# A change to a kernel

A Trainium2 kernel in raw Bass. Each change is traced through the code before it is run; then its result is given, and at the end why.

## The inputs

From the reference program:

~~~python
D_MODEL = 1024
BATCH = 1
SEQ = 256
DEPTH = 2
CHUNK = 64
Q_BLOCK = 128
EPS = 1e-6
SB_HEAD_DIM = 64
SB_WIDTH = D_MODEL // 2
SB_HEADS = SB_WIDTH // SB_HEAD_DIM
CONV_WIDTH = D_MODEL // 2
CONV_KERNEL = 31
EVEN_IN = 3 * SB_WIDTH + 2 * CONV_WIDTH
EVEN_MIX = SB_WIDTH + CONV_WIDTH
DIFF_HEAD_DIM = 64
DIFF_HEADS = D_MODEL // (2 * DIFF_HEAD_DIM)
DIFF_V_DIM = 2 * DIFF_HEAD_DIM
DIFF_QK_WIDTH = DIFF_HEADS * 2 * DIFF_HEAD_DIM
ODD_IN = 2 * DIFF_QK_WIDTH + DIFF_HEADS * DIFF_V_DIM
ODD_MIX = DIFF_HEADS * DIFF_V_DIM
ALIBI_MAX_EXP = 8.0
N_GROUPS = 4
EXPERTS_PER_GROUP = 8
N_EXPERTS = N_GROUPS * EXPERTS_PER_GROUP
TOP_K = 2
D_EXPERT = D_MODEL // 2
MOE_BLOCK = 256
N_EVEN = (DEPTH + 1) // 2
N_ODD = DEPTH // 2
kernel_name = "hybrid_stickbreak_conformer_diffattn_hmoe"
~~~

The reference program's inputs, by name, type and shape:

~~~text
x: float32 [1, 256, 1024]
c: float32 [1, 1024]
w_ada: float32 [2, 1024, 6144]
b_ada: float32 [2, 6144]
mix_norm_g: float32 [2, 1024]
ffn_norm_g: float32 [2, 1024]
even_w_in: float32 [1, 1024, 2560]
conv_b_glu: float32 [1, 1024]
conv_dw: float32 [1, 31, 512]
conv_dw_b: float32 [1, 512]
conv_ln_g: float32 [1, 512]
conv_ln_b: float32 [1, 512]
even_w_out: float32 [1, 1024, 1024]
odd_w_in: float32 [1, 1024, 3072]
qk_norm_q: float32 [1, 64]
qk_norm_k: float32 [1, 64]
lambda_q1: float32 [1, 64]
lambda_k1: float32 [1, 64]
lambda_q2: float32 [1, 64]
lambda_k2: float32 [1, 64]
diff_sub_g: float32 [1, 128]
odd_w_out: float32 [1, 1024, 1024]
moe_w_group: float32 [2, 1024, 4]
moe_b_group: float32 [2, 4]
moe_w_router: float32 [2, 1024, 32]
moe_b_router: float32 [2, 32]
moe_w_gate: float32 [2, 32, 1024, 512]
moe_w_up: float32 [2, 32, 1024, 512]
moe_w_down: float32 [2, 32, 512, 1024]
~~~

## The kernel

This version passes the check below. Parts that the changes do not touch are left out, as marked.

~~~python
import math
from contextlib import ExitStack
import concourse.bass as bass
from concourse import mybir
P = 128
F32 = mybir.dt.float32
BF16 = mybir.dt.bfloat16
I32 = mybir.dt.int32
U32 = mybir.dt.uint32
ALU = mybir.AluOpType
ACT = mybir.ActivationFunctionType
AX = mybir.AxisListType
# ... lines 13 to 17 left out
def build_trunk(nc, x, c, w_ada, b_ada, mix_norm_g, ffn_norm_g, even_w_in, conv_b_glu, conv_dw, conv_dw_b,
# ... lines 19 to 21 left out
    _, S, D = x.shape
    TB = S // P
    KD = D // P
    TAPS, CONV = conv_dw.shape[1:]
    CB = CONV // P
# ... lines 27 to 51 left out
    with ctx:
# ... lines 53 to 57 left out
        X = sb("x_tokens", [P, TB, D])
        HT = sb("h_or_mix_T", [P, KD, S])
# ... lines 60 to 62 left out
        SHIFT = sb("shift", [P, 4, KD])
        SCALE = sb("scale", [P, 4, KD])
# ... lines 65 to 71 left out
        BEFORE = sb("before", [P, P], BF16)
# ... lines 73 to 84 left out
        STAT = sb("norm_stat", [P, 6])
# ... lines 86 to 114 left out
        XN = part_of(4096, TB, KD, P)
# ... lines 116 to 118 left out
        CIN = part_of(3072, CB, S + PAD)
# ... lines 120 to 141 left out
        PICK = part_of(8960, KD, 32)
        XT = HT[:, :, :].rearrange("p k s -> p (k s)").rearrange("p (a k q) -> p a k q", a=2, k=KD)
# ... lines 144 to 155 left out
        PS = ctx.enter_context(nc.psum_tensor("psum", [P, 8, 512], F32))
# ... lines 157 to 186 left out
        ada_ready = sem("ada_ready")
# ... lines 188 to 190 left out
        xn_ready = sem("xn_ready")
        xn_turned = sem("xn_turned")
        h_dve = sem("h_dve")
        h_act = sem("h_act")
# ... lines 195 to 287 left out
        JOIN_BANK = {5: 4, 8: 7, 11: 5}
# ... lines 289 to 305 left out
        EVEN_COLS = (slice(3 * ATTN, 3 * ATTN + 2 * CONV), slice(2 * ATTN, 3 * ATTN), slice(0, 2 * ATTN))
# ... lines 307 to 338 left out
        def turned_banks(stage, t):
            if stage == 0:
                return ((0, 6), (2, 7))[t]
            if (stage, t) == (1, 0):
                return 2, 7
            return (0, 1) if (t == 0) == (stage == 0) else (2, 3)
# ... lines 345 to 368 left out
        def overflow_loads(sp, L):
# ... lines 370 to 372 left out
            with sp.If(count > SLOT):
                with sp.Fori(0, ROUNDS) as r:
                    with sp.Fori(0, NE) as q:
# ... lines 376 to 378 left out
                        for w, src in enumerate((gate_src, up_src, down_src)):
                            sp.dma_start(expert_slab(w), src[L, :, bass.ds(q, 1), :].rearrange("p e n -> p (e n)")).then_inc(m["slabs"], 16)
                sp.wait_ge(m["added"], 4 * NE * ROUNDS)
        @block.sync
        def _(sp):
            def load_fixed(n, kind, arg, free=None, rest_free=None):
                if kind == "ada":
                    src = ada_src[arg // 6, :, :, (arg % 6) * D:(arg % 6 + 1) * D]
                    dst = wide(n)
                elif kind == "odd_in":
                    src, dst = odd_in_src[:, :, 1024 * arg:1024 * (arg + 1)], wide(n)
                else:
                    src, dst = out_srcs[kind], wide(n)
# ... lines 392 to 394 left out
                sp.dma_start(dst[:, 0:first], src[:, 0:first]).then_inc(slab_in[SPOT[n]], 16)
                if rest_free is not None:
                    sp.wait_ge(*rest_free)
                sp.dma_start(dst[:, first:KD], src[:, first:KD]).then_inc(rest_in[SPOT[n]], 16)
            def load_half(n, half):
                kind, arg = head_slabs[n][:2]
                if kind == "ada":
                    cols = slice(half * HALF, (half + 1) * HALF)
                    src, dst = ada_src[0, :, :, arg * D + cols.start:arg * D + cols.stop], wide(n)[:, :, cols]
                else:
                    cols = EVEN_COLS[arg]
                    src = even_in_src[half, :, :, cols]
                    dst = wide(n, cols.stop - cols.start)[:, half * KD // 2:(half + 1) * KD // 2]
                    if (arg, half) == (0, 0):
                        sp.dma_start(dst[:, :, 0:CONV], src[:, :, 0:CONV]).then_inc(value_cols_in, 16)
                        dst, src = dst[:, :, CONV:2 * CONV], src[:, :, CONV:2 * CONV]
                sp.dma_start(dst, src).then_inc((slab_in, rest_in)[half][SPOT[n]], 16)
            LAST = 6 * EP - 2
            def load_unit(L, k, half, quad):
                n = MOE0[L] + k
                src = (gate_src, up_src, down_src)[k % 6 // 2]
                sp.dma_start(region(n, half).rearrange("p (e n) -> p e n", e=1),
                             src[L, :, bass.ds(quad * WIDE + (k % 2 * 2 + half), 1), :]).then_inc(filled(n, half), 16)
# ... lines 418 to 427 left out
            def load_last_down(L):
# ... lines 429 to 434 left out
                for row, cols, arrived in ((2, slice(0, HALF), last_cols_in), (3, slice(0, HALF), last_cols_in),
                                           (2, slice(HALF, D), filled(n + 1, 0)), (3, slice(HALF, MOST), filled(n + 1, 1)),
                                           (3, slice(MOST, D), end_cols_in)):
# ... lines 438 to 440 left out
            def load_experts(L):
                def load_first(k, half):
                    if k < 2:
                        load_quarter(L, k, half)
                    elif k < 4:
# ... lines 446 to 458 left out
                if L == 0:
                    for experts, freed in ((slice(0, 2), (z_ready, NPAIR)), (slice(2, 3), (pv_done, NPAIR)),
                                           (slice(3, 4), (conv_out, 1))):
# ... lines 462 to 505 left out
            sp.dma_start(X[:, :, :], x[0].rearrange("(t p) d -> p t d", p=P)).then_inc(x_in, 16)
# ... lines 507 to 530 left out
            for u in range(4):
                h, t = divmod(u, 2)
                sp.wait_ge(x_added, 2 * ADDS - 4 + u + 1)
                sp.dma_start(out[0, t * P:(t + 1) * P, h * HALF:(h + 1) * HALF],
                             X[:, t, h * HALF:(h + 1) * HALF]).then_inc(out_stored, 16)
# ... lines 536 to 593 left out
        def _(act):
# ... lines 595 to 600 left out
            def load_vectors(pairs, arrived):
                with nc.allow_non_contiguous_dma(reason="small vectors"):
                    for dst, src in pairs:
                        act.dma_start(dst, src).then_inc(arrived, 16)
# ... lines 605 to 622 left out
            a.activation(CCOL[:, 1, :], CCOL[:, 1, :], ACT.Exp, scale=-1.0).then_inc(cond_exp, 1)
            def norm_statistics(stage, t):
                if stage:
                    act.wait_ge(x_added, ADDS - 1 + t)
                link(a.activation(XN[:, t, :, :].rearrange("p k q -> p (k q)"), X[:, t, :], ACT.Square,
                                  accum_out=STAT[:, t:t + 1]))
                link(a.activation(STAT[:, 2 + t:3 + t], STAT[:, t:t + 1], ACT.Ln, scale=1.0 / D, bias=EPSC[:, 0:1]))
                a.activation(STAT[:, 2 + t:3 + t], STAT[:, 2 + t:3 + t], ACT.Exp, scale=-0.5).then_inc(norm_stat, 1)
            def halves_statistics():
                for u in range(4):
                    h, t = divmod(u, 2)
                    act.wait_ge(x_added, ADDS - 4 + u + 1)
                    link(a.activation(XN[:, t, 4 * h:4 * h + 4, :].rearrange("p k q -> p (k q)"), X[:, t, h * HALF:(h + 1) * HALF],
                                      ACT.Square, scale=D ** -0.5, accum_out=STAT[:, 4 * (1 - h) + t:4 * (1 - h) + t + 1]))
                    if h == 0:
                        link(a.activation(STAT[:, 4 + t:5 + t], STAT[:, 4 + t:5 + t], ACT.Identity, bias=EPSC[:, 0:1]))
                    else:
                        link(a.activation(STAT[:, 2 + t:3 + t], STAT[:, t:t + 1], ACT.Ln, scale=1.0, bias=STAT[:, 4 + t:5 + t]))
                        a.activation(STAT[:, 2 + t:3 + t], STAT[:, 2 + t:3 + t], ACT.Exp, scale=-0.5).then_inc(norm_stat, 1)
            def mixed_squares(L, t):
                for h in range(2):
                    act.wait_ge(x_mixed, 4 * L + 2 * t + h + 1)
                    link(a.activation(XN[:, t, 4 * h:4 * h + 4, :].rearrange("p k q -> p (k q)"), X[:, t, h * HALF:(h + 1) * HALF],
                                      ACT.Square, scale=D ** -0.5, accum_out=STAT[:, 4 * (1 - h) + t:4 * (1 - h) + t + 1]))
                    if h == 0:
                        link(a.activation(STAT[:, 4 + t:5 + t], STAT[:, 4 + t:5 + t], ACT.Identity, bias=EPSC[:, 0:1]))
            def mixed_rstd(t):
                link(a.activation(STAT[:, 2 + t:3 + t], STAT[:, t:t + 1], ACT.Ln, scale=1.0, bias=STAT[:, 4 + t:5 + t]))
                a.activation(STAT[:, 2 + t:3 + t], STAT[:, 2 + t:3 + t], ACT.Exp, scale=-0.5).then_inc(norm_stat, 1)
            def take_turned(stage, t):
# ... lines 653 to 658 stand in the diff
                bank = turned_banks(stage, t)[1]
                for k in range(KD // 2, KD):
                    ins = a.activation(HT[:, k, t * P:(t + 1) * P], PS[:, bank, (k % 4) * P:(k % 4 + 1) * P], ACT.Identity,
                                       scale=SCALE[:, stage, k:k + 1], bias=SHIFT[:, stage, k:k + 1])
                ins.then_inc(h_act, 1)
            def copy_partials(n):
                act.wait_ge(ada_summed, sums_by(n))
                a.copy(PART[:, PART_SLOT[n], :], PS[:, ADA_BANK[n], 0:256]).then_inc(ada_copied, 1)
            act.wait_ge(x_in, 16)
            act.wait_ge(consts_ready, 1)
# ... lines 669 to 673 left out
            for t in range(TB):
                modulate(0, t)
# ... lines 676 to 687 left out
            def take_projection(u):
# ... lines 689 to 691 left out
                elif u < 14:
# ... lines 693 to 702 left out
            def sigmoid(t, done):
                link(a.activation(t, t, ACT.Exp, scale=-1.0))
                link(a.activation(t, t, ACT.Ln, bias=1.0))
                a.activation(t, t, ACT.Exp, scale=-1.0).then_inc(done, 1)
# ... lines 707 to 714 left out
            def soft_logs(i):
# ... lines 716 to 721 left out
                link(a.activation(v, v, ACT.Exp, scale=-1.0))
                a.activation(v, v, ACT.Ln, bias=1.0).then_inc(softlog, 1)
            def take_heads(i):
                act.wait_ge(pv_done, i + 1)
                a.copy(HT[:, i, :], PS[:, 7, 0:S]).then_inc(heads_out, 1)
# ... lines 727 to 746 left out
            link(a.activation(RSTD[:, :], PS[:, 6, S:2 * S], ACT.Ln, scale=1.0 / CONV, bias=EPSC[:, 0:1]))
            a.activation(RSTD[:, :], RSTD[:, :], ACT.Exp, scale=-0.5).then_inc(conv_rstd, 1)
            act.wait_ge(conv_floor, 1)
            sigmoid(CSQ[:, :, :], conv_exp)
            def moe(L):
# ... lines 752 to 758 left out
                for t in range(TB):
                    act.wait_ge(norm_stat, 2 * stage + t + 1)
                    a.activation(XN[:, t, :, :], X[:, t, :].rearrange("p (q k) -> p k q", k=KD), ACT.Identity,
                                 scale=STAT[:, 2 + t:3 + t]).then_inc(xn_ready, 1)
# ... lines 763 to 765 left out
                for t in range(TB):
                    a.activation(RT[:, 8 + 2 * t:10 + 2 * t, :].rearrange("p a b -> p (a b)")[:, 0:NG],
                                 GL8[:, t, 0:NG], ACT.Exp, bias=RT[:, 0, t:t + 1],
# ... lines 769 to 773 left out
                def spread(count, buf):
                    act.wait_ge(gathered, count * 2)
                    for k in range(KD // 2, KD):
                        a.activation(XT[:, buf, k, :], PS[:, 2 + k // 4, (k % 4) * P:(k % 4 + 1) * P], ACT.Identity,
                                     scale=SCALE[:, stage, k:k + 1], bias=SHIFT[:, stage, k:k + 1]).then_inc(xt_act, 1)
                for n, part in enumerate(FIRST_ORDER):
                    act.wait_ge(first_gathered, 8 * L + 2 * n + 2)
                    k = 2 * part + 1
                    a.activation(XT[:, 0, k, :], PS[:, 3, 0:P], ACT.Identity,
                                 scale=SCALE[:, stage, k:k + 1], bias=SHIFT[:, stage, k:k + 1]).then_inc(xt_act, 1)
                a.preload_act_table_set("exp_and_others")
                def quad(i, j, last=False):
                    n = i * UNROLL + (EP * L + j)
                    act.wait_ge(gate_done, n + 1)
                    a.activation(TH[:, :], PS[:, 0, :], ACT.Tanh, scale=0.5).then_inc(tanh_done, 1)
# ... lines 789 to 800 left out
                act.wait_ge(count_ready, L + 1)
                count = act.value_load(CNTI[0:1, 0:1], min_val=0, max_val=S)
                with act.If(count > SLOT):
                    with act.Fori(0, NE * ROUNDS) as step:
                        act.wait_ge(m["gate"], step + 1)
                        a.activation(TH[:, :], PS[:, 0, :], ACT.Tanh, scale=0.5).then_inc(m["tanh"], 1)
                        act.wait_ge(m["turned"], step + 1)
                        a.copy(SWT[:, 0, :, :].rearrange("p t s -> p (t s)"), PS[:, 5, 0:TB * P]).then_inc(m["copied"], 1)
                        a.copy(HIDT[:, :, :].rearrange("p k s -> p (k s)"), PS[:, 4, :]).then_inc(m["copied"], 1)
                    act.wait_ge(m["added"], 4 * NE * ROUNDS)
            moe(0)
# ... lines 812 to 819 stand in the diff
                    for t in range(TB):
                        v = SCo[:, h % 2, cc, t * P:(1 + 2 * t) * P]
                        k = 2 * cc + t
                        ins = a.activation(v, v, ACT.Exp, bias=STo[:, h % 2, 4 + k:5 + k], accum_out=STo[:, h % 2, 8 + k:9 + k])
                        ins.then_inc(scores_exp, 1)
            act.wait_ge(lam_sum, 1)
            a.activation(LAM[:, 2:4], LAM[:, 0:2], ACT.Exp).then_inc(lam_exp, 1)
            def take_values(n):
                act.wait_ge(proj_done, 18 + 16 + n + 1)
                half, t = divmod(n, 2)
                a.copy(Vo[:, t, half * HALF:(half + 1) * HALF], PS[:, 6 if n != 1 else 7, :]).then_inc(v_out, 1)
            for u in range(18):
# ... lines 832 to 842 left out
                if u % 2 == 0 and u:
# ... lines 844 to 848 left out
                    link(a.activation(rstd, PS[:, 4:6, 0:S], ACT.Ln, scale=1.0 / HD, bias=EPSC[:, 0:1]))
                    a.activation(rstd, rstd, ACT.Exp, scale=-0.5).then_inc(qk_rstd, 1)
# ... lines 851 to 854 left out
            def out_rstd(h):
# ... lines 856 to 858 left out
                link(a.activation(RSo[:, :], PS[:, 7, 0:S], ACT.Ln, scale=1.0 / P, bias=EPSC[:, 0:1]))
                a.activation(RSo[:, :], RSo[:, :], ACT.Exp, scale=-0.5).then_inc(o_rstd, 1)
# ... lines 861 to 874 left out
        def _(dve):
# ... lines 876 to 888 left out
            def take_modulation(n):
                L, j = divmod(n, 6)
                st = 2 * L + j // 3
                if j % 3 < 2:
                    if n in COPIED:
                        dve.wait_ge(ada_copied, copies_by(n))
                        sums, picked = PART[:, PART_SLOT[n], :], PART[:, 0, :].rearrange("p (k q) -> p k q", k=KD)
                    else:
                        if n in WEIGHTED:
                            dve.wait_ge(rows_summed, WEIGHTED.index(n) + 1)
                        else:
                            dve.wait_ge(ada_summed, sums_by(n))
                        sums, picked = PS[:, ADA_BANK[n], 0:256], PICK
                    link(v.tensor_tensor(picked.rearrange("p k q -> p q k"), sums.rearrange("p (q k) -> p q k", k=KD),
                                         OWN[:, :].unsqueeze(2).broadcast_to([P, 32, KD]), ALU.mult))
                    link(v.tensor_reduce((SHIFT, SCALE)[j % 3][:, st, :], picked, AX.X, ALU.add))
                if j in (0, 3):
                    v.tensor_tensor(SHIFT[:, st, :], SHIFT[:, st, :], BADA[:, n, :], ALU.add).then_inc(ada_ready, 1)
                elif j in (1, 4):
                    link(v.tensor_tensor(SCALE[:, st, :], SCALE[:, st, :], BADA[:, n, :], ALU.add))
                    v.scalar_tensor_tensor(out=SCALE[:, st, :], in0=SCALE[:, st, :], scalar=1.0, in1=GAIN[:, st, :],
                                           op0=ALU.add, op1=ALU.mult).then_inc(ada_ready, 1)
                else:
                    if n in WEIGHTED:
                        dve.wait_ge(rows_summed, WEIGHTED.index(n) + 1)
                    else:
                        dve.wait_ge(ada_joined, {5: 1}[n])
                    row = GATE[:, j // 3, :]
                    if L == 0:
                        dve.wait_ge(vectors_in, 16 * N_VECTORS)
                    else:
                        dve.wait_ge(gate_bias_in, 32)
                    link(v.tensor_tensor(row[:, 0:HALF], PS[:, 6, :], row[:, 0:HALF], ALU.add))
                    v.tensor_tensor(row[:, HALF:D], PS[:, JOIN_BANK[n], :], row[:, HALF:D], ALU.add).then_inc(ada_ready, 1)
# ... lines 923 to 929 stand in the diff
                v.tensor_scalar(dst, src, STAT[:, 2 + t:3 + t], None, ALU.mult).then_inc(xn_ready, 1)
            def take_half(n, half):
                if half:
                    dve.wait_ge(ada_summed, sums_by(n))
                else:
                    dve.wait_ge(half_summed, n + 1)
                ks = slice(half * KD // 2, (half + 1) * KD // 2)
                picked, dst = PICK[:, 0:KD // 2, :], (SHIFT, SCALE)[n][:, 0, ks]
                link(v.tensor_tensor(picked.rearrange("p k q -> p q k"),
                                     PS[:, ADA_BANK[n], half * P:(half + 1) * P].rearrange("p (q k) -> p q k", k=KD // 2),
                                     OWN[:, :].unsqueeze(2).broadcast_to([P, 32, KD // 2]), ALU.mult))
                link(v.tensor_reduce(dst, picked, AX.X, ALU.add))
                ins = v.tensor_tensor(dst, dst, BADA[:, n, ks], ALU.add)
                if n:
                    link(ins)
                    ins = v.scalar_tensor_tensor(out=dst, in0=dst, scalar=1.0, in1=GAIN[:, 0, ks], op0=ALU.add, op1=ALU.mult)
                if half:
                    ins.then_inc(ada_ready, 1)
                else:
                    link(ins)
            def modulate(stage, t):
                if stage:
                    dve.wait_ge(ada_ready, 3 * stage + 2)
                dve.wait_ge(xn_turned, 4 * stage + 2 * t + 1)
                bank = turned_banks(stage, t)[0]
                for k in range(KD // 2):
# ... lines 956 to 961 stand in the diff
                    u = 2 * t + h
                    dve.wait_ge(wout_done, 4 * L + u + 1)
                    y = PS[:, mixed_banks[L][u], :]
                    link(v.tensor_tensor(y, y, GATE[:, 0, h * HALF:(h + 1) * HALF], ALU.mult))
                    xs = X[:, t, h * HALF:(h + 1) * HALF]
                    v.tensor_tensor(xs, y, xs, ALU.add).then_inc(x_mixed, 1)
            dve.wait_ge(consts_ready, 1)
            v.tensor_reduce(OWN[:, :], IDENT[:, :].rearrange("p (g q) -> p q g", g=4), AX.X, ALU.add)
            for t in range(TB):
                normalise(0, t)
# ... lines 972 to 977 left out
            for t in range(TB):
                modulate(0, t)
# ... lines 980 to 982 left out
            for dst, first in ((BADA[:, 3:5, :], 0), (GAIN[:, 1:2, :], 2), (BADA[:, 6:8, :], 3), (BADA[:, 9:11, :], 5),
                               (GAIN[:, 2:4, :], 7)):
                v.tensor_copy(dst, turned[:, first:first + dst.shape[1], :])
# ... lines 986 to 1004 left out
            def conv_taps(lo, hi):
                for j in range(lo, hi):
                    for b in range(CB):
                        src = CIN[:, b, j:j + S]
                        tap = CV1[:, j * CB + b:j * CB + b + 1]
                        if j == 0:
                            ins = v.tensor_scalar(CACC[:, b, :], src, tap, CV2[:, 8 + b:9 + b], ALU.mult, ALU.add)
                        else:
                            dve.wait_ge(conv_done, CB * (j - 1) + b + 1)
                            ins = v.scalar_tensor_tensor(out=CACC[:, b, :], in0=src, scalar=tap, in1=CACC[:, b, :],
# ... lines 1015 to 1028 left out
            def add_blocks(tile):
                v.tensor_reduce(RSTD[:, :], tile.rearrange("p b s -> p s b"), AX.X, ALU.add).then_inc(conv_added, 1)
# ... lines 1031 to 1035 left out
            v.tensor_tensor(GATE[:, 0, :], GROW, GATE[:, 0, :], ALU.add).then_inc(ada_ready, 1)
# ... lines 1037 to 1042 left out
            take_modulation(3)
# ... lines 1044 to 1055 left out
            take_modulation(4)
# ... lines 1057 to 1068 left out
            for b in range(CB):
                ins = v.scalar_tensor_tensor(out=HT[:, NPAIR + b, :], in0=CACC[:, b, :],
# ... lines 1071 to 1079 left out
            for n in range(2):
                link(v.tensor_tensor(LAMV[:, 2 * n, :], LAMV[:, 2 * n, :], LAMV[:, 2 * n + 1, :], ALU.mult))
                ins = v.tensor_reduce(LAM[:, n:n + 1], LAMV[:, 2 * n, :], AX.X, ALU.add)
# ... lines 1083 to 1094 left out
            def moe(L):
                stage = 2 * L + 1
                for t in range(TB):
                    add_mixed(L, t, range(2) if t == 0 else range(1, 2))
                    if t == 0:
                        dve.wait_ge(router_packed, 2)
                        dve.wait_ge(ada_ready, 3 * stage + 2)
                        v.tensor_tensor(WRS[:, :, :], WR[:, L, :, :], SCALE[:, stage, :].unsqueeze(2).broadcast_to([P, KD, NL]),
                                        ALU.mult).then_inc(router_ready, 1)
                        add_mixed(L, 1, range(1))
                    dve.wait_ge(xn_turned, 4 * stage + 2 * t + 1)
                    v.tensor_copy(HT[:, 0:KD // 2, t * P:(t + 1) * P],
                                  PS[:, turned_banks(stage, t)[0], :].rearrange("p (k q) -> p k q", q=P)).then_inc(h_dve, 1)
# ... lines 1108 to 1113 left out
                for t in range(TB):
                    ins = v.scalar_tensor_tensor(out=LGS[:, t, :], in0=PS[:, 7, t * NL:(t + 1) * NL], scalar=STAT[:, 2 + t:3 + t],
# ... lines 1116 to 1148 left out
                link(v.tensor_reduce(RANK.rearrange("p t s -> p s t"), ONEHOT[:, 0:2, :, :], AX.X, ALU.add))
# ... lines 1150 to 1159 left out
                def spread(count, buf):
                    dve.wait_ge(gathered, count * 2 - 1)
                    for k in range(KD // 2):
                        v.tensor_scalar(XT[:, buf, k, :], PS[:, 2 + k // 4, (k % 4) * P:(k % 4 + 1) * P],
                                        SCALE[:, stage, k:k + 1], SHIFT[:, stage, k:k + 1],
                                        ALU.mult, ALU.add).then_inc(xt_dve, 1)
                def add_combined(done, units=range(4)):
                    for u in units:
                        h, t = divmod(u, 2)
                        dve.wait_ge(combined, done + u + 1)
                        xs = X[:, t, h * HALF:(h + 1) * HALF]
# ... lines 1171 to 1175 left out
                link(v.tensor_reduce(CNT[:, :], PS[:, 0, 0:NE], AX.X, ALU.max))
                v.tensor_copy(CNTI[:, :], CNT[:, :]).then_inc(count_ready, 1)
                def scale_gathered(n):
                    dve.wait_ge(first_gathered, 8 * L + 2 * n + 1)
                    k = 2 * FIRST_ORDER[n]
                    v.tensor_scalar(XT[:, 0, k, :], PS[:, 2, 0:P], SCALE[:, stage, k:k + 1], SHIFT[:, stage, k:k + 1],
# ... lines 1182 to 1191 left out
                take_modulation(6 * L + 5)
                dve.wait_ge(ada_ready, 6 * (L + 1))
                if L == 0:
                    take_modulation(6)
                    take_modulation(7)
# ... lines 1197 to 1231 left out
                def finish_columns(n):
                    done = 4 * (EP + 1) * L + 4 * EP
                    def scale_cols(bank, cols):
                        return v.tensor_tensor(YS[:, cols], PS[:, bank, 0:cols.stop - cols.start], GATE[:, 1, cols], ALU.mult)
                    def add_cols(t, bank, cols):
                        xs = X[:, t, cols]
                        return v.tensor_tensor(xs, PS[:, bank + t, 0:cols.stop - cols.start], xs, ALU.add)
                    most, end = slice(HALF, MOST), slice(MOST, D)
                    dve.wait_ge(down_done, n * 2 + 1)
                    scale_cols(6, slice(0, HALF)).then_inc(y_ready, 1)
# ... lines 1242 to 1261 left out
                with dve.If(count > SLOT):
                    v.tensor_scalar(RANK[:, :, :], RANK[:, :, :], float(SLOT2 - SLOT), None, ALU.add).then_inc(m["dve"], 1)
                    with dve.Fori(0, ROUNDS) as r:
# ... lines 1265 to 1272 left out
                        with dve.Fori(0, NE) as q:
# ... lines 1274 to 1291 left out
                            for k in range(KD):
                                ins = v.tensor_scalar(XT[:, 0, k, :], PS[:, 2 + k // 4, (k % 4) * P:(k % 4 + 1) * P],
                                                      SCALE[:, stage, k:k + 1], SHIFT[:, stage, k:k + 1], ALU.mult, ALU.add)
# ... lines 1295 to 1303 left out
                                                   op0=ALU.mult, op1=ALU.mult).then_inc(m["dve"], 1)
                            dve.wait_ge(m["down"], step * 2 + 2)
                            for h in range(2):
                                v.tensor_tensor(YS[:, h * HALF:(h + 1) * HALF], PS[:, 6 + h, :],
                                                GATE[:, 1, h * HALF:(h + 1) * HALF], ALU.mult).then_inc(m["dve"], 1)
                            for u in range(4):
                                t, h = divmod(u, 2)
                                dve.wait_ge(m["combined"], step * 4 + (u + 1))
                                xs = X[:, t, h * HALF:(h + 1) * HALF]
                                v.tensor_tensor(xs, PS[:, u, :], xs, ALU.add).then_inc(m["added"], 1)
                    dve.wait_ge(m["added"], 4 * NE * ROUNDS)
# ... lines 1315 to 1322 stand in the diff
            weighed = [0]
            def weigh(n, lo, hi):
                s = slab_index("ada", n)
                for k in range(lo, hi):
                    if k == 0:
                        dve.wait_ge(slab_in[SPOT[s]], landed(s, 0))
                        if n != 8:
                            dve.wait_ge(rows_summed, WEIGHTED.index(n))
                        ins = v.tensor_scalar(ROWS, wide(s)[:, k, :], CCOL[:, 1, k:k + 1], None, ALU.mult)
                    else:
                        if k == ADA_FIRST:
# ... lines 1334 to 1342 left out
                    elif k < KD - 1:
# ... lines 1344 to 1347 left out
            for u in range(16):
                dve.wait_ge(qk_rstd, u // 2 + 1)
                dst, gain = (QTo, CV2[:, 24:25]) if u < 8 else (KTo, CV2[:, 22:23])
                v.scalar_tensor_tensor(out=dst[:, u % 8, :], in0=PS[:, u % 4, 0:S], scalar=gain, in1=RSp[:, u // 2 % 2, u % 2, :],
# ... lines 1352 to 1354 left out
                if u == 13:
                    take_modulation(8)
                if u in (13, 15):
                    weigh(9, 2 * (u - 13), 2 * (u - 11))
            def biased(h):
# ... lines 1360 to 1363 left out
                for cc in range(2):
                    for t in range(TB):
                        at = slice(t * P, (1 + 2 * t) * P)
                        k = 2 * cc + t
                        ins = v.tensor_tensor_reduce(SCo[:, h % 2, cc, at], PS[:, cc, at], BIAS[:, h % 2, at],
                                                     1.0, LOWEST, ALU.add, ALU.max, STo[:, h % 2, k:k + 1])
                link(ins)
                v.tensor_scalar(STo[:, h % 2, 4:8], STo[:, h % 2, 0:4], -1.0, None, ALU.mult).then_inc(scores_max, 1)
            def head_out(h):
                dve.wait_ge(o_rstd, h + 1)
                if h == 0:
                    dve.wait_ge(first_tile_read, 1)
                v.scalar_tensor_tensor(out=HT[:, h, :], in0=PS[:, 3, 0:S], scalar=CV2[:, 23:24], in1=RSo[:, :],
                                       op0=ALU.mult, op1=ALU.mult).then_inc(o_out, 1)
            biased(0)
# ... lines 1379 to 1385 stand in the diff
                link(v.reciprocal(st[:, 12:16], st[:, 8:12]))
                v.tensor_scalar(st[:, 16:18], st[:, 14:16], LAM[:, 5:6], None, ALU.mult)
                if h >= 1:
                    dve.wait_ge(diff_turned, h)
                for t in range(TB):
                    at = slice(t * P, (1 + 2 * t) * P)
                    ins = v.tensor_scalar(SCo[:, h % 2, 0, at], SCo[:, h % 2, 0, at], st[:, 12 + t:13 + t], None, ALU.mult)
                link(ins)
                for t in range(TB):
# ... lines 1395 to 1408 stand in the diff
        @block.tensor
        def _(pe):
            def mm(out_, lhsT, rhs, first, last, **kw):
                return pe.matmul(out_, lhsT, rhs, start=first, stop=last, **kw)
            def keep_warm(bank, n):
                for _ in range(n):
                    mm(PS[:, bank, 0:P], IDENT[:, :], IDENT[:, :], True, True, skip_group_check=True)
            def slab_ready(n):
                pe.wait_ge(slab_in[SPOT[n]], landed(n, 0))
            def rest_ready(n):
                pe.wait_ge(rest_in[SPOT[n]], landed(n, 1))
            def modulation_sums(n, lo=0, hi=KD):
                s = slab_index("ada", n)
                if lo == 0:
# ... lines 1423 to 1425 left out
                    elif n > 1:
                        pe.wait_ge(ada_ready, {2: 1, 6: 2, 7: 3, 4: 4}[n])
# ... lines 1428 to 1435 left out
                elif hi == KD // 2:
                    ins.then_inc(ada_half, 1)
            def norm_columns(n):
                pe.wait_ge(norm_in[n], 16 * (2, 6)[n])
                bank, at, row, r = ((1, 0, NROW0, 6), (3, S, NROW1, 9))[n]
                tiles = (KD // 2, KD)[n]
                cols = row.rearrange("p (q k) -> p k q", k=tiles)
                for k in range(tiles):
                    ins = pe.transpose(PS[:, bank, at + r * k:at + r * (k + 1)], cols[0:r, k, :], IDENT[0:r, 0:r])
# ... lines 1445 to 1468 left out
            def gate_join(n):
                pe.wait_ge(ada_copied, copies_by(n))
                for g in range(4):
                    bank, at = (6, JOIN_BANK[n])[g // 2], 256 * (g % 2)
                    ins = mm(PS[:, bank, at:at + 256], IDENT[:, 32 * g:32 * g + 1].broadcast_to([P, P]), PART[:, PART_SLOT[n], :],
                             True, True, skip_group_check=True)
                ins.then_inc(ada_joined, 1)
            def small_columns():
                pe.wait_ge(rows_in, 16 * N_ROWS)
                pe.transpose(PS[:, 3, 0:TAPS * CB], CROW[0:TAPS * CB, 0, :], IDENT[0:TAPS * CB, 0:TAPS * CB]).then_inc(rows_turned, 1)
                pe.transpose(PS[:, 3, P:P + 23], CROW[0:23, 1, :], IDENT[0:23, 0:23]).then_inc(rows_turned, 1)
            def turn_xn(stage, t):
                if stage % 2:
# ... lines 1482 to 1490 stand in the diff
            def h_in_place(stage, blocks):
                pe.wait_ge(h_dve, 2 * stage + blocks)
                pe.wait_ge(h_act, 2 * stage + blocks)
            def project_T(bank, w, cols, first_of=None, tiles=range(KD)):
                for k in tiles:
                    if first_of is not None and k == KD // 2:
                        rest_ready(first_of)
                    ins = mm(PS[:, bank, 0:S], w[:, k, cols:cols + P], HT[:, k, :], k == 0, k == KD - 1,
                             skip_group_check=True)
                return ins
            def project(bank, w, cols, t, first_of=None):
                for k in range(KD):
                    if first_of is not None and k == KD // 2:
                        rest_ready(first_of)
                    ins = mm(PS[:, bank, :], HT[:, k, t * P:(t + 1) * P], w[:, k, cols:cols + HALF], k == 0, k == KD - 1)
                return ins
            mixed = {}
            def mix_out(L, u, blocks):
                t, h = divmod(u, 2)
                slab = slab_index(("even_out", "odd_out")[L], 0)
                if (L, 0) not in mixed:
                    slab_ready(slab)
                    rest_ready(slab)
                    pe.wait_ge(ada_ready, (3, 10)[L])
                if (L, u) == (1, 2) and (L, u) not in mixed:
                    pe.wait_ge(ada_ready, 11)
                done = mixed.setdefault((L, u), set())
                for k in blocks:
                    ins = mm(PS[:, mixed_banks[L][u], :], HT[:, k, t * P:(t + 1) * P], wide(slab)[:, k, h * HALF:(h + 1) * HALF],
# ... lines 1520 to 1534 left out
            def project_glu(units, half):
                for u in units:
                    bank, at = u % CB, u // CB * S
# ... lines 1538 to 1543 left out
                    for tokens in (slice(0, P), slice(P, S)) if u == 0 else (slice(0, S),):
                        pe.wait_ge((h_dve, h_act)[half], tokens.stop // P)
                        for k in range(half * KD // 2, (half + 1) * KD // 2):
                            ins = mm(PS[:, bank, at + tokens.start:at + tokens.stop], wide(glu)[:, k, u * P:(u + 1) * P],
                                     HT[:, k, tokens], k == 0 and at + tokens.start == 0, k == KD - 1, skip_group_check=True)
# ... lines 1549 to 1578 left out
            def logits(i):
# ... lines 1580 to 1583 left out
                for h in range(2):
                    r = slice(h * HD, (h + 1) * HD)
# ... lines 1586 to 1597 left out
            def values(i):
# ... lines 1599 to 1601 left out
                for h in range(2):
                    cols = slice(i * P + h * HD, i * P + (h + 1) * HD)
# ... lines 1604 to 1634 left out
            pe.wait_ge(ada_ready, 5)
# ... lines 1636 to 1648 left out
            def moe(L):
# ... lines 1650 to 1657 left out
                def shift_row(tiles):
                    for k in tiles:
                        for e in range(2):
                            ins = mm(PS[e * HD:(e + 1) * HD, 6, 0:NL], SHIFT[:, stage, k:k + 1].broadcast_to([P, HD]),
# ... lines 1662 to 1664 left out
                for t in range(TB):
# ... lines 1666 to 1671 left out
                    h_in_place(stage, t + 1)
                    for k in range(KD):
                        for e in range(2):
                            at = t * P + e * HD
                            ins = mm(PS[e * HD:(e + 1) * HD, 7, t * NL:(t + 1) * NL], HT[:, k, at:at + HD],
# ... lines 1677 to 1693 left out
                def gather(buf, done):
                    for k in range(KD):
                        for t in range(TB):
                            ins = mm(PS[:, 2 + k // 4, (k % 4) * P:(k % 4 + 1) * P], XN[:, t, k, :], SG[:, buf, t, :],
# ... lines 1698 to 1723 left out
                def gather_part(part):
                    for k in (2 * part, 2 * part + 1):
                        for t in range(TB):
                            ins = mm(PS[:, 2 + k % 2, 0:P], XN[:, t, k, :], SG[:, 0, t, :], t == 0, t == TB - 1)
# ... lines 1728 to 1753 left out
                def narrow_last(slabs, later):
                    y, added = 2 * (EP + 1) * (L + 1), ADDS * (L + 1) - 4
                    def rows(row, w, bank, cols):
                        for e in range(WIDE):
                            ins = mm(PS[e * SLOT:(e + 1) * SLOT, bank, 0:cols.stop - cols.start],
# ... lines 1759 to 1765 left out
                    left, most, end = slice(0, HALF), slice(HALF, MOST), slice(MOST, D)
                    for half in range(2):
                        pe.wait_ge(filled(slabs[0], half), later + landed(slabs[0], half))
                    for row in range(2):
                        for bank, cols in ((6, left), (7, most), (END_BANK, end)):
                            ins = rows(row, of_pair(row), bank, cols)
# ... lines 1772 to 1793 left out
                def combine_cols(t, bank, cols):
                    return mm(PS[:, bank + t, 0:cols.stop - cols.start], SWT[:, (UNROLL + 1) % 2, t, :], YS[:, cols],
                              True, True, skip_group_check=True)
                def widen_one(bank, w, xt, done):
                    for k in range(KD):
                        ins = mm(PS[:, bank, :], xt[:, k, :], w[:, k * F:(k + 1) * F], k == 0, k == KD - 1)
# ... lines 1800 to 1811 left out
                        ins = pe.transpose(PS[:, 4, k * P:(k + 1) * P], HID[:, k, :], IDENT[:, :])
                    return ins
                def combine(buf, done, y, units=range(4)):
                    for u in units:
                        h, t = divmod(u, 2)
                        if u == 2:
                            pe.wait_ge(y_ready, y)
                        if u >= 2:
                            pe.wait_ge(x_added, done + u - 1)
                        mm(PS[:, 4 + t, :], SWT[:, buf, t, :], YS[:, h * HALF:(h + 1) * HALF], True, True).then_inc(combined, 1)
                if L == 0:
# ... lines 1823 to 1829 stand in the diff
                    adds = i * (4 * UNROLL) + (ADDS * L + 1 + 4 * j)
                    def slabs(matrix):
                        return [MOE0[L] + 6 * j + 2 * matrix + half for half in range(2)]
                    later = i * (16 * GROUP)
                    if first:
                        widen_first(slabs(0), XT[:, j % 2], 4 * EP * L)
                    else:
                        pe.wait_ge(xt_dve, i * (4 * UNROLL) + 4 * (EP * L + j + 1))
                        pe.wait_ge(xt_act, i * (4 * UNROLL) + 4 * (EP * L + j + 1))
                        widen(0, slabs(0), later, XT[:, j % 2], gate_done)
# ... lines 1840 to 1844 left out
                    pe.wait_ge(ada_ready, 6 * (L + 1))
# ... lines 1846 to 1887 left out
                            pe.wait_ge(m["copied"], step * 2 + 2)
                            for h in range(2):
                                narrow_one(expert_slab(2), h, m["down"])
                            pe.wait_ge(m["dve"], st + 12)
                            for u in range(4):
                                t, h = divmod(u, 2)
                                mm(PS[:, u, :], SWT[:, 0, t, :], YS[:, h * HALF:(h + 1) * HALF],
                                   True, True).then_inc(m["combined"], 1)
                    pe.wait_ge(m["added"], 4 * NE * ROUNDS)
            moe(0)
# ... lines 1898 to 1904 stand in the diff
                    pe.wait_ge(qk_rstd, w)
                lower, upper = slice(0, HD), slice(HD, P)
                for u, rows, to in ((0, lower, lower), (0, upper, upper), (1, upper, lower), (1, lower, upper)):
                    ins = mm(PS[to, 4 + u, 0:S], ONES[rows, 0:HD], SQp[rows, w % 2, u, :], True, True, skip_group_check=True)
                ins.then_inc(qk_mean, 1)
            def scores(h):
                if h == 0:
                    pe.wait_ge(qk_out, 16)
                if h:
                    pe.wait_ge(scores_max, h)
                for t in range(TB):
                    for cc in range(2):
                        r = slice(cc * HD, (cc + 1) * HD)
# ... lines 1918 to 1920 left out
            def project_values(n, tiles):
                s = slab_index("odd_in", 2)
                half, t = divmod(n, 2)
                if n == 0:
                    slab_ready(s)
                    rest_ready(s)
                    pe.wait_ge(ada_ready, 9)
                if n > 1 and tiles[0] == 0:
                    pe.wait_ge(v_out, (1, 3)[n - 2])
                for k in tiles:
                    ins = mm(PS[:, 6 if n != 1 else 7, :], HT[:, k, t * P:(t + 1) * P], wide(s)[:, k, half * HALF:(half + 1) * HALF],
# ... lines 1932 to 1935 left out
                    ins.then_inc(proj_done, 1)
            FORE, AFT = range(KD // 2), range(KD // 2, KD)
            for u in range(16):
                s = slab_index("odd_in", 0 if u < 8 else 1)
                if u in (0, 8):
                    slab_ready(s)
                if u >= 4:
                    pe.wait_ge(qk_out, u - 3)
                first_of = s if u == 8 else None
                if u == 14:
# ... lines 1946 to 1955 stand in the diff
                    ins = project_T(u % 4, wide(s), (u % 8) * P, first_of)
                ins.then_inc(proj_done, 1)
                if u % 2 == 0 and u:
                    head_sums(u // 2 - 1)
            project_values(0, FORE)
            head_sums(7)
            project_values(0, AFT)
            project_values(1, FORE)
            scores(0)
            project_values(1, AFT)
# ... lines 1966 to 2040 left out
~~~

## The check

Each version is built for the chip and then run in the instruction-level simulator with its race detector on. The run must end, and the outputs must be finite and agree with the reference within bounds. A version can fail by a data race, a semaphore race, a deadlock, NaN or inf, wrong values, a read of memory that it has not written, or a refusal by the build. The simulator fills memory that was never written with NaN and refuses most reads of bytes that still belong to an earlier tile.

## Change 1, to the kernel above

~~~diff
--- before.py
+++ after.py
@@ -653,6 +653,13 @@
                 act.wait_ge(xn_turned, 4 * stage + 2 * t + 2)
                 bank = turned_banks(stage, t)[1]
                 a.copy(HT[:, KD // 2:KD, t * P:(t + 1) * P], PS[:, bank, :].rearrange("p (k q) -> p k q", q=P)).then_inc(h_act, 1)
+            def modulate_columns(t, ks):
+                act.wait_ge(xn_turned, 4 * 2 + 2 * t + 1 + ks[0] // 4)
+                bank = turned_banks(2, t)[ks[0] // 4]
+                for k in ks:
+                    ins = a.activation(HT[:, k, t * P:(t + 1) * P], PS[:, bank, (k % 4) * P:(k % 4 + 1) * P], ACT.Identity,
+                                       scale=SCALE[:, 2, k:k + 1], bias=SHIFT[:, 2, k:k + 1])
+                return ins
             def modulate(stage, t):
                 act.wait_ge(ada_ready, 3 * stage + 2)
                 act.wait_ge(xn_turned, 4 * stage + 2 * t + 2)
@@ -812,8 +819,9 @@
             a.preload_act_table_set("natural_log_exp_and_others")
             halves_statistics()
             act.dma_start(GATE[:, 1, :], b_ada[1, 5 * D:6 * D].partition_broadcast(P)).then_inc(gate_bias_in, 16)
-            for t in range(TB):
-                modulate(2, t)
+            act.wait_ge(ada_ready, 3 * 2 + 2)
+            for half in range(2):
+                modulate_columns(0, range(4 * half, 4 * half + 4)).then_inc(h_act, 1)
             def exps(h):
                 act.wait_ge(scores_max, h + 1)
                 for cc in range(2):
@@ -923,7 +931,11 @@
             def normalise(stage, t):
                 dve.wait_ge(norm_stat, 2 * stage + t + 1)
                 if stage:
-                    src, dst = X[:, t, :].rearrange("p (q k) -> p k q", k=KD), XN[:, t, :, :]
+                    for half in range(2):
+                        ks = slice(half * KD // 2, (half + 1) * KD // 2)
+                        v.tensor_scalar(XN[:, t, ks, :], X[:, t, :].rearrange("p (q k) -> p k q", k=KD)[:, ks], STAT[:, 2 + t:3 + t],
+                                        None, ALU.mult).then_inc(xn_ready, 1)
+                    return
                 else:
                     src = X[:, t, :].rearrange("p (h q k) -> p h k q", h=2, k=KD // 2)
                     dst = XN[:, t, :, :].rearrange("p (h k) q -> p h k q", h=2)
@@ -956,6 +968,13 @@
                     ins = v.tensor_scalar(HT[:, k, t * P:(t + 1) * P], PS[:, bank, k * P:(k + 1) * P], SCALE[:, stage, k:k + 1],
                                           SHIFT[:, stage, k:k + 1], ALU.mult, ALU.add)
                 ins.then_inc(h_dve, 1)
+            def modulate_columns(t, ks):
+                dve.wait_ge(xn_turned, 4 * 2 + 2 * t + 1 + ks[0] // 4)
+                bank = turned_banks(2, t)[ks[0] // 4]
+                for k in ks:
+                    ins = v.tensor_scalar(HT[:, k, t * P:(t + 1) * P], PS[:, bank, (k % 4) * P:(k % 4 + 1) * P],
+                                          SCALE[:, 2, k:k + 1], SHIFT[:, 2, k:k + 1], ALU.mult, ALU.add)
+                return ins
             def add_mixed(L, t, halves=range(2)):
                 dve.wait_ge(ada_ready, 9 if L else 3)
                 for h in halves:
@@ -1315,8 +1334,9 @@
             moe(0)
             for t in range(TB):
                 normalise(2, t)
-            for t in range(TB):
-                modulate(2, t)
+            dve.wait_ge(ada_ready, 3 * 2 + 2)
+            for half in range(2):
+                modulate_columns(1, range(4 * half, 4 * half + 4)).then_inc(h_dve, 1)
             dve.wait_ge(lam_exp, 1)
             link(v.tensor_tensor(LAM[:, 4:5], LAM[:, 3:4], LAM[:, 2:3], ALU.subtract))
             link(v.tensor_scalar(LAM[:, 5:6], LAM[:, 4:5], -LAM0, None, ALU.add))
@@ -1379,7 +1399,7 @@
             biased(1)
             take_modulation(9)
             behind_head = {0: (10, 0, 2), 1: (10, 2, 4), 2: (10, 4, 6), 3: (10, 6, 8),
-                           5: (11, 0, 1), 6: (11, 1, 3), 7: (11, 3, 4)}
+                           6: (11, 0, 2), 7: (11, 2, 4)}
             for h in range(NH):
                 dve.wait_ge(scores_exp, 4 * (h + 1))
                 st = STo[:, h % 2, :]
@@ -1395,14 +1415,14 @@
                     at = slice(t * P, (1 + 2 * t) * P)
                     v.scalar_tensor_tensor(out=PRo[:, at], in0=SCo[:, h % 2, 1, at], scalar=st[:, 16 + t:17 + t],
                                            in1=SCo[:, h % 2, 0, at], op0=ALU.mult, op1=ALU.add).then_inc(diff_ready, 1)
+                if h == 5:
+                    take_modulation(10)
                 if h in behind_head:
                     weigh(*behind_head[h])
                 if h + 2 < NH:
                     biased(h + 2)
                 if h:
                     head_out(h - 1)
-                if h == 4:
-                    take_modulation(10)
             weigh(11, KD // 2, KD)
             head_out(NH - 1)
             moe(1)
@@ -1482,9 +1502,12 @@
                     pe.wait_ge(x_mixed, 4 * (stage // 2) + 2 * t + 2)
                     src = X[:, t, :].rearrange("p (q k) -> p k q", k=KD)
                 else:
-                    pe.wait_ge(xn_ready, 2 * stage + t + 1)
                     src = XN[:, t]
                 for b, bank in enumerate(turned_banks(stage, t)):
+                    if stage == 2:
+                        pe.wait_ge(xn_ready, 2 * stage + 2 * t + b + 1)
+                    elif stage == 0 and b == 0:
+                        pe.wait_ge(xn_ready, t + 1)
                     for k in range(4):
                         ins = pe.transpose(PS[:, bank, k * P:(k + 1) * P], src[:, 4 * b + k, :], IDENT[:, :])
                     ins.then_inc(xn_turned, 1)
@@ -1823,7 +1846,7 @@
                     gate_join(5)
                 else:
                     keep_warm(1, 9)
-                pe.wait_ge(xn_ready, 2 * stage + 2)
+                pe.wait_ge(xn_ready, 2 * stage + 2 + 2 * L)
                 pe.wait_ge(slots_built, 2 * (EP * L + 1))
                 def quad(i, j, first=False, last=False):
                     n = i * UNROLL + (EP * L + j)
@@ -1898,7 +1921,8 @@
             keep_warm(6, 8)
             for t in range(TB):
                 turn_xn(2, t)
-            pe.wait_ge(h_dve, 2 * 2 + TB)
+            pe.wait_ge(h_dve, 2 * 2 + 1)
+            pe.wait_ge(h_act, 2 * 2 + 1)
             def head_sums(w):
                 pe.wait_ge(qk_squared, 2 * w + 2)
                 if w:
@@ -1946,10 +1970,9 @@
                     add_rows(8)
                 if u == 0:
                     for w in (0, 2, 1, 3):
-                        if w == 1:
-                            pe.wait_ge(h_act, 2 * 2 + TB)
                         project_T(w, wide(s), w * P, None, range(KD // 2))
                     rest_ready(s)
+                    h_in_place(2, TB)
                 if u < 4:
                     ins = project_T(u, wide(s), u * P, None, range(KD // 2, KD))
                 else:
~~~

### Trace

1. The hunks in order:
   - act gains `modulate_columns(t, ks)`: waits on `xn_turned`, reads `turned_banks(2, t)`, writes `HT`.
   - act stage 2: tile 0 in two halves, each incrementing `h_act`.
   - dve `normalise`, stage 2: two half writes of `XN`, two `xn_ready` increments per tile.
   - dve gains its own `modulate_columns`.
   - dve stage 2: tile 1 in two halves, each incrementing `h_dve`.
   - `behind_head`: slab 11 in two pieces, at heads 6 and 7.
   - `take_modulation(10)` goes from the end of head 4 to head 5, before `weigh`.
   - `turn_xn`: its `xn_ready` wait goes inside the bank loop.
   - tensor `moe`: `xn_ready` wait becomes `2 * stage + 2 + 2 * L`.
   - tensor, before projection: waits for `h_dve` 5 and `h_act` 5 instead of `h_dve` 6.
   - tensor `u == 0`: the `h_act` wait at `w == 1` goes; `h_in_place(2, TB)` comes after the four half projections.

2. Does the `xn_ready` count still match its waits? Stage 0 gives 1 and 2; act's stage 1 gives 3 and 4; stage 2 now gives 5, 6, 7, 8; stage 3 gives 9 and 10. `turn_xn(2, t)` waits `2 * stage + 2 * t + b + 1`: (0,0) 5, (0,1) 6, (1,0) 7, (1,1) 8. Stage 0 waits `t + 1` at `b == 0`. In `moe`, L=0 gives 2+2+0 = 4, and L=1 gives 6+2+2 = 10. All visible waits agree.

3. Do the halves of `normalise` cover what each transpose group reads? `ks` is 0..3 then 4..7, and group `b` reads `src[:, 4 * b + k, :]`, k = 0..3. The source has shape [128, 4, 128] after `[:, ks]`, as does `XN[:, t, ks, :]`. Act's square scratch in the same `XN` precedes the write: `norm_stat` 5 comes after both squares of tile 0 and 6 after both of tile 1. The operands are in SBUF with a [P, 1] scalar, which VectorE takes. This closes.

4. The banks for stage 2: `return (0, 1) if (t == 0) == (stage == 0) else (2, 3)`. For t=0 the test is True == False, so (2, 3); for t=1 it is False == False, so (0, 1). Act therefore reads bank 2, then bank 3. Dve reads bank 0, then bank 1. Each reads all 512 columns of a bank, in four pieces of 128.

5. The waits of the new columns: `4 * 2 + 2 * t + 1 + ks[0] // 4`. Act waits 9 for bank 2 and 10 for bank 3; dve waits 11 for bank 0 and 12 for bank 1. Two earlier stages gave 8 and each transpose group adds one, so bank 2 is 9, bank 3 is 10, bank 0 is 11 and bank 1 is 12. Every read follows its transposes. `ada_ready` 8 is awaited on both engines beforehand, which covers `SHIFT` and `SCALE`.

6. Can the wider area of `HT` that act and dve now write collide with `XT`, which aliases it? Act now writes columns 0..127 of every k, including k 0..3, which is `XT` buffer 0. Act's statistics wait for `x_added` up to its last value of the layer, and those adds need the combines, which need the last expert products that read `XT`. Dve makes those adds itself. The order holds.

7. The increments of `h_act` and `h_dve`: before stage 2 each stands at 4. Value 5 now means half 0 (k 0..3) of the engine's own tile; 6 means half 1 as well. The total per stage is still 2, so stage 3 keeps its counts.

8. Data for the first half projections: `project_T(w, wide(s), w * P, None, range(KD // 2))` reads `HT[:, k, :]`, k 0..3, all 256 tokens. Tile 0 of these needs `h_act` 5, tile 1 needs `h_dve` 5. Both are awaited. For the moving data this is enough.

9. Where do those projections write? `mm(PS[:, bank, 0:S], ...)` with bank = w, in the order 0, 2, 1, 3. Is each bank free? Bank 0: dve's reads end at `h_dve` 5, awaited. Bank 2: act's reads end at `h_act` 5, awaited. Bank 1, w=1: dve's reads of bank 1 are half 1 of tile 1, which end at `h_dve` 6. Bank 3, w=3: act's reads end at `h_act` 6.

10. Is anything between able to order w=1 after `h_dve` 6? The loop body is now the bare `project_T` call. With `first_of` None, `project_T` contains no wait. The `qk_out` wait applies to `u >= 4` only. `rest_ready(s)` and `h_in_place(2, TB)` stand after the loop. `slab_ready(s)` before it waits for a DMA of weights; nothing printed makes that load follow `h_dve` 6. The old code waited for `h_act` 6 at w=1, and its banks 1 and 3 were exactly act's.

11. The trip by hand: dve finishes k=3 of tile 1 in bank 0 and raises `h_dve` to 5, then starts `tensor_scalar` on bank 1, columns 0..127. Tensor passes 5 and 5, runs four matmuls into bank 0 and four into bank 2, then the first matmul of w=1 with `start` true overwrites bank 1, columns 0..255, on all 128 partitions. Dve may be reading those columns for k=4 and k=5, or others of the same bank. The Trainium skill's PSUM page calls a TensorE write and a VectorE read in one bank and quadrant at once a collision that hardware does not arbitrate. Bank 3 against act has the same gap. Even without overlap in time, no semaphore orders the overwrite after the read.

12. The later hunks: `weigh(11, 0, 2)` and `weigh(11, 2, 4)` still cover k 0..3 before `weigh(11, KD // 2, KD)`. `take_modulation(10)` still precedes the first piece of slab 11. The tensor lines that place `add_rows(10)` and the waits for `ada_ready` 11 inside the head loop are left out, so a stall there cannot be judged. That code comes after the projection in any case.

13. Weighing: counts, halves and shapes agree, and no deadlock shows before the projection. The write of bank 1 against dve's read, and of bank 3 against act's, lacks any order on every schedule. A race detector should report it at the first of these half projections.

Verdict before the run: it fails with a data race (chance of passing: 4 in 100).

### Result

The version failed with a data race.

~~~text
PsumBankConflict: PSUM bank conflict (core 0): PE WRITE(psum) and the earlier DVE READ(psum) both use PSUM bank 1, partitions 0-31, and nothing orders them: the earlier instruction is DVE instruction #471 and engine PE is only synchronized with DVE instructions through #467.
Prior Instruction I-2344 : DVE TensorScalarPtr out=[dt.float32@h_or_mix_T_set+1920:[[2048, 128], [1, 128]]] in=[dt.float32@psum_set+896:[[4096, 128], [1, 128]], dt.float32@scale_set+23:[[32, 128], [1, 1]], dt.float32@shift_set+23:[[32, 128], [1, 1]]] op0=AluOpType.mult reverse0=False op1=AluOpType.add reverse1=False apply_transpose=False is_tensor_scalar_addr=False is_scalar_tensor_tensor=False is_tensor_tensor_scan=False negate_second_output=False  update:S[h_dve]++1
Current Instruction I-5029 :  PE Matmult out=[dt.float32@psum_set+512:[[4096, 128], [1, 256]]] in=[dt.float32@h_or_mix_T_set:[[2048, 128], [1, 256]], dt.float32@weight_ring_set+8320:[[32768, 128], [1, 128]]] start_tensor_calc=True stop_tensor_calc=False tile_size=(128, 128) tile_position=(0, 0) 
~~~

## Trying a fix

Steps 9 to 11 found it: PE I-5029 is the `start` matmul of `w == 1` into bank 1; DVE #471, I-2344, reads that bank for k = 7 and raises `h_dve` to 6, while PE knows DVE only through #467. Bank 3 lacks `h_act` 6 likewise.

~~~diff
--- before.py
+++ after.py
@@ -1971,4 +1971,8 @@
                 if u == 0:
                     for w in (0, 2, 1, 3):
+                        if w == 1:
+                            pe.wait_ge(h_dve, 2 * 2 + TB)
+                        if w == 3:
+                            pe.wait_ge(h_act, 2 * 2 + TB)
                         project_T(w, wide(s), w * P, None, range(KD // 2))
                     rest_ready(s)
~~~

`h_dve` 6 follows the last read of bank 1, and `h_act` 6 that of bank 3, so each overwrite is ordered. Both engines reach 6 after `xn_turned` 12 and 10, which earlier transposes supply, so no cycle arises. Banks 0 and 2 keep their waits for 5. The remaining risk is a hidden fault in the head loop, where `take_modulation(10)` moved and the matching tensor lines are left out. Chance of passing: 87 in 100.

The patched version passed the check.

The run confirms that waiting for `h_dve` 6 at w=1 and `h_act` 6 at w=3 satisfies the check; the patched version was not run on a chip. The patch cures the fault and keeps every part of the change. It gives up the overlap of w=1 with the end of dve's second half, and of w=3 with the end of act's. `h_in_place(2, TB)` after the loop now repeats both waits and orders nothing more. No run tested the later hunks alone.

## Why change 1 failed

The PSUM page gives the rule, bank and quadrant: a TensorE write and a VectorE read overlapping there at the same time raise an error, and the read mostly returns wrong data, so a run on a chip can end with that error and wrong values. Before the change, the tensor engine waited for `h_dve` 6 before the loop, when dve read banks 0 and 2, and for `h_act` 6 before the banks that act read.

The trace in hindsight. The forecast before the first run was right. Steps 9 to 11 decided it, and they hold. The bank 3 fault against act, also named, is not reported in the failing run; the patched version waits for `h_act` 6 there, so it lacks it. Its pass closes, in simulation, the doubt of step 12 about a stall in the head loop, whose lines are left out. Step 6 rested partly on left-out lines for the expert products reading `XT`; the pass agrees with its conclusion.

To carry over. When a change moves which engine reads a PSUM bank, or splits one completion count into halves, recheck for every later matmul into each bank that a wait, its own or an earlier one on its queue, orders it after the last read of that bank in the quadrants it writes, and not only after the arrival of its operands.
